# A change to a kernel

A Trainium2 kernel in Tile for eight cores. Each change is traced through the code before it is run; then its result is given, and at the end why.

## The inputs

From the reference program:

~~~python
D_MODEL = 1024
BATCH = 1
SEQ = 1024
DEPTH = 2
N_Q_A = 8
N_KV_A = 2
HEAD_DIM_A = 64
W_A = N_Q_A * HEAD_DIM_A
W_KV_A = N_KV_A * HEAD_DIM_A
WINDOW = 128
BLOCK = 128
N_HEADS_B = 4
HEAD_DIM_B = 128
W_B = N_HEADS_B * HEAD_DIM_B
N_HEADS_C = 4
DK_C = 128
DV_C = 256
WK_C = N_HEADS_C * DK_C
WV_C = N_HEADS_C * DV_C
GATE_RANK = 16
GATE_TEMP = 16.0
N_MEM = 256
N_HEADS_M = 4
HEAD_DIM_M = 128
W_M = N_HEADS_M * HEAD_DIM_M
CHUNK = 16
EPS = 1e-6
MASK_VALUE = -1e30
MIN_GATE = 1e-30
N_EVEN = (DEPTH + 1) // 2
N_ODD = DEPTH // 2
EVEN_SIZES = (W_A, W_KV_A, W_KV_A, W_A, W_B, W_B, W_B, W_B, W_B, W_M, W_M)
ODD_SIZES = (WK_C, WK_C, WV_C, WV_C, GATE_RANK, GATE_RANK, W_M, W_M)
EVEN_IN = sum(EVEN_SIZES)
ODD_IN = sum(ODD_SIZES)
MIX_EVEN = W_A + W_B + W_M
MIX_ODD = WV_C + W_M
kernel_name = "hybrid_bidir_swa_hgrn2_gla_mem"
_drawn_inputs = setup_float32
def setup_float32(seed: int = 0) -> dict:
    key = jax.random.key(0)
    ks = jax.random.split(key, 18)
    nrm = lambda k, shape, scale: jax.random.normal(k, shape, jnp.float32) * scale
    return {
        "x": nrm(ks[0], (BATCH, SEQ, D_MODEL), 1.0),
        "mem": nrm(ks[1], (BATCH, N_MEM, D_MODEL), 1.0),
        "norm_even": 1.0 + nrm(ks[2], (N_EVEN, D_MODEL), 0.02),
        "w_in_even": nrm(ks[3], (N_EVEN, D_MODEL, EVEN_IN), D_MODEL ** -0.5),
        "sink": nrm(ks[4], (N_EVEN, N_Q_A), 0.5),
        "lb_param": nrm(ks[5], (N_EVEN, 2, W_B), 0.5),
        "hgrn_norm": 1.0 + nrm(ks[6], (N_EVEN, W_B), 0.02),
        "w_out_even": nrm(ks[7], (N_EVEN, MIX_EVEN, D_MODEL), MIX_EVEN ** -0.5),
        "norm_odd": 1.0 + nrm(ks[8], (N_ODD, D_MODEL), 0.02),
        "w_in_odd": nrm(ks[9], (N_ODD, D_MODEL, ODD_IN), D_MODEL ** -0.5),
        "w_gate_up": nrm(ks[10], (N_ODD, 2, GATE_RANK, WK_C), GATE_RANK ** -0.5),
        "b_gate": nrm(ks[11], (N_ODD, 2, WK_C), 0.1),
        "gla_norm": 1.0 + nrm(ks[12], (N_ODD, WV_C), 0.02),
        "w_out_odd": nrm(ks[13], (N_ODD, MIX_ODD, D_MODEL), MIX_ODD ** -0.5),
        "mem_norm": 1.0 + nrm(ks[14], (D_MODEL,), 0.02),
        "w_mem_kv": nrm(ks[15], (DEPTH, D_MODEL, 2 * W_M), D_MODEL ** -0.5),
        "final_norm": 1.0 + nrm(ks[16], (D_MODEL,), 0.02),
    }
def setup_float32(seed=0):
    import zlib
    import numpy as np
    out = dict(_drawn_inputs(seed))
    spreads = {}
    factors = {'norm_even': 4.539,
     'sink': 8.0,
     'hgrn_norm': 6.768,
     'norm_odd': 3.461,
     'b_gate': 3.184,
     'gla_norm': 6.894,
     'mem_norm': 8.0,
     'final_norm': 2.858}
    for name, (base, spread) in spreads.items():
        noise = np.random.default_rng([zlib.crc32(name.encode()), seed]).standard_normal(out[name].shape)
        drawn = base * np.exp(spread * noise) if base else spread * noise
        out[name] = __import__('jax').numpy.asarray(drawn.astype(out[name].dtype))
    for name, factor in factors.items():
        out[name] = (out[name] * factor).astype(out[name].dtype)
    return out
def setup_inputs():
    return {k: jnp.asarray(v).astype(jnp.bfloat16) for k, v in setup_float32(0).items()}
~~~

## The kernel

This version passes the check below. Parts that the changes do not touch are left out, as marked.

~~~python
import numpy as np
from concourse import mybir, bass
from concourse.libnrt import (
    TRN2_NUM_CORES_PER_NODE,
    PhysicalAddress,
    get_dma_mask_from_physical,
    logical_to_physical_core_id,
)
from concourse.kernels.custom_comms.operand import DstId, remote_transfer
from concourse.kernels.custom_comms.mesh import tile_mesh_allgather_device
BF = mybir.dt.bfloat16
F32 = mybir.dt.float32
AF = mybir.ActivationFunctionType
ALU = mybir.AluOpType
AX = mybir.AxisListType
G8 = [list(range(8))]
NODE = TRN2_NUM_CORES_PER_NODE
NEG = -1e30
def input_shard_spec():
    return {}
def _phys(node_id_4):
    return [logical_to_physical_core_id(lg, node_id_4, trn_type="TRN2") for lg in range(NODE)]
# ... lines 23 to 43 left out
class Group:
    def __init__(self, tc, outs, n):
        self.tc, self.outs, self.n = tc, outs, n
        self.cm = tc.collective(replica_groups=G8, shared_outs=outs, sems=n + 1)
        self.cc = self.cm.__enter__()
        self.passed = self.cc.remote_sem_update_broadcast(self.cc.sems[n]).ins
    def send(self, i, targets, src_of, dst_of, engines=16, ns=None, wait=True):
        cc, tc = self.cc, self.tc
        same = _writes(0, targets, engines) == _writes(1, targets, engines)
        for arm in tc.SwitchCoreId([mybir.EngineType.Pool], n=NODE if same else 4 * NODE):
            rank, ws = _writes(arm.node_id_4 & 1, targets, engines)[arm.pa.phys]
            tr = []
            for t, pd, m in ws:
                pa = PhysicalAddress.from_phys(pd)
                tr.append(remote_transfer(
                    dst_ids=[DstId(rid=pa.rid, pnc=pa.pnc)], dma_engine_mask=m,
                    remote_sem=cc.sems[i].sem, src=src_of(rank, t), dst=dst_of(rank, t)))
            cc.remote_dma_fused(tr)
        if wait:
            self.wait(i, engines, ns)
    def wait(self, i, engines, ns=None):
        self.cc.wait_inc(self.cc.sems[i], engines, acquire=[self.outs[i]], expected_ns=ns)
# ... lines 66 to 84 left out
    def close(self, ns=None):
        self.cc.wait_inc(self.cc.sems[self.n], self.passed.remote_sem_inc(), acquire=[self.outs[-1]], expected_ns=ns)
        self.cm.__exit__(None, None, None)
def p2p(tc, outs, targets, src_of, dst_of, engines=16, ns=None):
    g = Group(tc, outs, 1)
    g.send(0, targets, src_of, dst_of, engines, ns)
    g.close()
def _half(r):
    return [r - r % 4 + j for j in range(4)]
def _masks():
    s = np.arange(32)[:, None]
    t = np.arange(32)[None, :]
    out = []
    for l in range(5):
        par = (s >> (l + 1)) == (t >> (l + 1))
        sb, tb = (s >> l) & 1, (t >> l) & 1
        out.append(par & (sb == 0) & (tb == 1))
        out.append(par & (sb == 1) & (tb == 0))
    out += [s == t, np.zeros((32, 32), bool)]
    m = np.stack(out, 1).astype(np.float32)
    return np.tile(m, (4, 1, 1)).reshape(128, 12 * 32)
def kernel(tc, ins, outs):
# ... lines 107 to 111 left out
    DBG = globals().get("DBG")
    def dbg(name, ap):
        if DBG is not None:
            d = nc.dram_tensor("dbg_" + name, list(ap.shape), ap.dtype)
            nc.sync.dma_start(out=d.ap() if hasattr(d, "ap") and callable(d.ap) else d[:], in_=ap)
# ... lines 117 to 133 left out
    with tc.sbuf_pool(name="sb", bufs=1) as sb, tc.sbuf_pool(name="wk", bufs=2) as wk, \
            tc.psum_pool(name="ps", bufs=1) as pp:
        nct = [0]
        def T(shape, dt=BF, pool=sb, **k):
            nct[0] += 1
            return pool.tile(shape, dt, name=f"t{nct[0]}", **k)
        def big():
            return pp.tile([128, 512], F32, name="psbig", tag="big", bufs=4)
        def trp():
            return pp.tile([128, 8, 128], BF, name="pstr", tag="tr", bufs=2)
        dma = nc.sync.dma_start
        mm = nc.tensor.matmul
        V = nc.vector
        ACT = nc.scalar.activation
        P = nc.gpsimd
# ... lines 149 to 161 left out
        def wload(dst, src, off, n):
            dma(out=dst, in_=src[:, bass.ds(off, n)].rearrange("(k p) n -> p k n", p=128))
# ... lines 164 to 207 left out
        wZ1 = T([128, 8, 416], BF, sb, tag="wZ")
# ... lines 209 to 230 left out
        def warm(n, cols=512):
            p = big()
            for _ in range(n):
                mm(p[:, 0:cols], lhsT=zt[:, 0:128], rhs=zt[:, 0:cols], start=True, stop=True)
        maskt = cb[:, 512:896].rearrange("p (l t) -> p l t", t=32)
        def rstd(ms, n, rmul=None):
            r = T([128, n], F32)
            v = T([128, n], F32)
            P.tensor_scalar(v[:], ms, 1e-6, None, op0=ALU.add)
            P.tensor_tensor(r[:], v[:], mhalf[:, 0:n], op=ALU.pow)
            if rmul is not None:
                V.tensor_tensor(r[:], r[:], rmul, op=ALU.mult)
            return r
# ... lines 244 to 249 left out
        ET = mybir.EngineType
        man0 = tc.manual_schedule(engines={ET.PE, ET.DVE, ET.Activation, ET.Pool})
        man0.__enter__()
        warm(12)
        pt = big()
        mm(pt[:, 0:18], lhsT=nrm[:], rhs=ident[0:18, 0:18], start=True, stop=True)
        V.tensor_copy(gcol[:], pt[:, 0:18])
        V.tensor_scalar(negb[:, 0:2], gcol[:, 16:18], -1.0, None, op0=ALU.mult)
        V.tensor_scalar(negb[:, 2:4], gcol[:, 16:18], 1.0 / 16, None, op0=ALU.mult)
        def hilo_t(src):
            p = trp()
            for k in range(8):
                nc.tensor.transpose(p[:, k, :], src[:, k * 128:(k + 1) * 128], ident)
            return p
        def act_pr(p, go):
            pr = T([128, 8, 128], F32, wk, tag="pr")
            for k in range(8):
                ACT(pr[:, k], p[:, k], AF.Copy, scale=gcol[:, go + k:go + k + 1])
            return pr
        def hilo(p, go, hi, lo):
            pr = act_pr(p, go)
            ACT(hi, pr[:], AF.Copy)
            return lambda: P.tensor_tensor(lo, pr[:], hi, op=ALU.subtract)
        def sumsq(src, dst):
            junk = T([128, 1024], BF, wk, tag="junk", bufs=1)
            ACT(junk[:], src, AF.Square, scale=1.0 / 32, accum_out=dst)
        def xstat_a(b0, b1):
            V.tensor_scalar(vx[:, b0:b1], ssx[:, b0:b1], 1e-6, None, op0=ALU.add)
            P.tensor_tensor(rx[:, b0:b1], vx[:, b0:b1], mhalf[:, b0:b1], op=ALU.pow)
        def xstat_b(b0, b1):
            for b in range(b0, b1):
                V.tensor_scalar(diag[:, b], ident, rx[:, b:b + 1], None, op0=ALU.mult)
        g8 = gcol[:, 0:8].unsqueeze(2).to_broadcast([128, 8, 128])
        xps = []
        for b in range(4):
            p = trp() if b < 2 else pp.tile([128, 8, 128], BF, name="pstr2", tag="lv", bufs=2)
# ... lines 286 to 294 left out
        def lo_of(b, pr):
            bl = slice(b * 128, (b + 1) * 128)
            P.tensor_tensor(xL[:, :, bl], pr[:], xT[:, :, bl], op=ALU.subtract)
        def v_lo(b):
            pr = T([128, 8, 128], F32, wk, tag="pr")
            V.tensor_tensor(pr[:], xps[b][:], g8, op=ALU.mult)
            lo_of(b, pr)
# ... lines 302 to 304 left out
        def proj_g(pairs, m, n=512, every=2048):
            p = big()
            nl = len(pairs)
            c = 0
            for i, (w, rhs) in enumerate(pairs):
                for k in range(8):
                    mm(p[0:m, 0:n], lhsT=w(k), rhs=rhs(k), start=(i == 0 and k == 0), stop=(i == nl - 1 and k == 7))
                    c += n
                    if c >= every and not (i == nl - 1 and k == 7):
                        c = 0
                        yield
            return p
        def now(gen):
            while True:
                try:
                    next(gen)
                except StopIteration as e:
                    return e.value
        def proj(w, m, rhs, n=512):
            return now(proj_g([(w, rhs)], m, n))
        def rowbc(b0, n, rB):
            p = big()
            mm(p[:, 0:n * 128], lhsT=onesf[:], rhs=diag[:, b0:b0 + n].rearrange("p b t -> p (b t)"), start=True, stop=True)
            ACT(rB, p[:, 0:n * 128], AF.Copy)
        rB = T([128, 640], F32, sb, tag="rB")
        rh = T([128, 5], F32)
        def split(p, n, mul, rb, hi, lo):
            f = T([128, 512], F32, wk, tag="spl")
            V.scalar_tensor_tensor(f[:, 0:n], p[:, 0:n], mul, rb, op0=ALU.mult, op1=ALU.mult)
            ACT(hi, f[:, 0:n], AF.Copy)
            P.tensor_tensor(lo, f[:, 0:n], hi, op=ALU.subtract)
        class Filler:
            def __init__(self, fns):
                def chain():
                    for f in fns:
                        yield from f()
                        yield
                self.it = chain()
            def step(self, n):
                for _ in range(n):
                    if next(self.it, self) is self:
                        return
        class Scan:
            def __init__(self, qraw, Qs, Ks, fs, ksum, dv):
                self.qraw, self.Qs, self.Ks, self.tots, self.ksum, self.dv = qraw, Qs, Ks, fs, ksum, dv
                self.msk = T([128, 11, 4, 32], BF, wk, tag="msk", bufs=1)
                self.lv = {}
                self.pend = None
                self.split, self.kpool, self.late = False, False, []
                self.W = T([128, 2, 16], F32, wk, tag="Wend", bufs=1)
            def small(self, slot, K, Q):
                t = slot // 4
                if t not in self.lv:
                    self.lv[t] = pp.tile([128, 4, 4, 32], F32, name="lv", tag="lv", bufs=2)
                for c in range(4):
                    for b in range(4):
                        o = c * 128 + b * 32
                        mm(self.lv[t][32 * b:32 * b + 32, slot % 4, c, :], lhsT=K[:, o:o + 32], rhs=Q[:, o:o + 32], start=True, stop=True)
                if slot % 4 == 3 or slot == 10:
                    self.pend = (t, 4 if t < 2 else 3)
            def masks(self):
                if self.pend is not None:
                    t, n = self.pend
                    self.pend = None
                    src, eng = self.lv[t], V
                    if self.split and t < 2:
                        src, eng = T([128, 4, 4, 32], BF, wk, tag=f"PTa{t}", bufs=1), P
                        ACT(src[:], self.lv[t][:], AF.Copy)
                    go = lambda: eng.tensor_tensor(self.msk[:, 4 * t:4 * t + n], src[:, 0:n],
                                                   maskt[:, 4 * t:4 * t + n, :].unsqueeze(2).to_broadcast([128, n, 4, 32]), op=ALU.mult)
                    if self.split and t < 2:
                        self.late.append(go)
                    else:
                        go()
            def level(self, l, d):
# ... lines 380 to 382 left out
                if l < 5:
                    self.small(2 * l + d, K, Q)
                    if l == 4 and d == 1:
                        self.small(10, self.ksum, self.qraw)
                elif l < 7:
                    if l == 5 and d == 0:
                        self.abig = pp.tile([128, 4, 128], F32, name="abig", tag="lv", bufs=2)
# ... lines 390 to 396 left out
                if l == 7:
                    if d == 0:
                        self.p7 = big()
                    for j in range(2):
                        se, te = (2 * j, 2 * j + 1) if d == 0 else (2 * j + 1, 2 * j)
                        mm(self.p7[:, (2 * d + j) * 128:(2 * d + j + 1) * 128], lhsT=K[:, se * 128:se * 128 + 128],
                           rhs=Q[:, te * 128:te * 128 + 128], start=True, stop=True)
                if l == 7 and d == 1:
                    self.A7 = T([128, 4, 128], BF, wk, tag="A7", bufs=1)
                    ACT(self.A7[:].rearrange("p a b -> p (a b)"), self.p7[:], AF.Copy)
                tv = t[:].rearrange("p (n two) -> p n two", two=2)
                nt = T([128, n2], F32, wk, tag=f"tot{l}_{d}", bufs=1)
# ... lines 409 to 415 left out
            def end_state(self, Vv):
                dv, Ks, tots, W = self.dv, self.Ks, self.tots, self.W
                n = tots[0].shape[1]
                V.tensor_copy(W[:, 0, n - 1:n], tabt[:, 4:5])
                V.tensor_copy(W[:, 1, 0:1], tabt[:, 5:6])
                for j in range(n - 2, -1, -1) if n <= 4 else ():
                    V.tensor_tensor(W[:, 0, j:j + 1], W[:, 0, j + 1:j + 2], tots[0][:, j + 1:j + 2], op=ALU.mult)
                if n > 4:
                    V.tensor_tensor_scan(W[:, 0, n - 2::-1], tots[0][:, n - 1:0:-1], onesf[:, 0:n - 1], tabt[:, 4:5], ALU.mult, ALU.mult)
                V.tensor_tensor_scan(W[:, 1, 1:n], tots[1][:, 0:n - 1], onesf[:, 0:n - 1], tabt[:, 5:6], ALU.mult, ALU.mult)
                Kc = [T([128, 512], BF, wk, tag=f"Kc{d}", bufs=1) for d in range(2)]
                for d in range(2):
                    (P if d and self.kpool else V).tensor_tensor(Kc[d][:].rearrange("p (n s) -> p n s", n=n), Ks[d][:].rearrange("p (n s) -> p n s", n=n),
                                    W[:, d, 0:n].unsqueeze(2).to_broadcast([128, n, 512 // n]), op=ALU.mult)
                yield
                ptr = big()
                for d in range(2):
                    for c in range(4):
                        mm(ptr[:, c * 128:(c + 1) * 128], lhsT=Kc[d][:, c * 128:(c + 1) * 128], rhs=ident, start=(d == 0 and c == 0), stop=(d == 1 and c == 3))
                KT = T([128, 4, 128], BF, wk, tag="KT", bufs=1)
                ACT(KT[:].rearrange("p a b -> p (a b)"), ptr[:], AF.Copy)
                yield
                u = big()
                for c in range(4):
                    mm(u[:, 0:dv], lhsT=KT[:, c, :], rhs=Vv[:, c, :], start=(c == 0), stop=(c == 3))
                snd = T([128, dv], BF, sb, tag="snd")
                ACT(snd[:], u[:, 0:dv], AF.Copy)
                if not hasattr(self, "R"):
                    self.open_remote()
                self.grp.send(0, lambda r: [r ^ 4], lambda r, t: snd[:], lambda r, t: self.R[:], 8, 3000)
                self.grp.close()
            def open_remote(self):
                self.R = T([128, self.dv], BF, sb, tag="R")
                self.grp = Group(tc, [self.R[:]], 1)
            def finish_levels(self):
                Ks, Qs, tots = self.Ks, self.Qs, self.tots
                self.p8 = [big(), big()]
                for d in range(2):
                    for j in range(2):
                        s0, t0 = (j, 256) if d == 0 else (2 + j, 0)
                        mm(self.p8[d][:, j * 256:(j + 1) * 256], lhsT=Ks[d][:, s0 * 128:s0 * 128 + 128], rhs=Qs[d][:, t0:t0 + 256], start=True, stop=True)
                ab = T([128, 2], F32, wk, tag="ab")
                V.tensor_tensor(ab[:, 0:1], tots[0][:, 0:1], tabt[:, 6:7], op=ALU.mult)
                V.tensor_tensor(ab[:, 1:2], tots[1][:, 1:2], tabt[:, 7:8], op=ALU.mult)
                Qc = self.Qc = [T([128, 512], BF, wk, tag=f"Qc{d}", bufs=1) for d in range(2)]
                A7 = self.A7
                A8 = T([128, 8, 128], BF, wk, tag="A8", bufs=1)
                ACT(A8[:, 0:4].rearrange("p a b -> p (a b)"), self.p8[0][:], AF.Copy)
                V.tensor_copy(A8[:, 4:8].rearrange("p a b -> p (a b)"), self.p8[1][:])
                for d, sl, sc in ((0, slice(0, 256), tabt[:, 5:6]), (0, slice(256, 512), ab[:, 0:1]),
                                  (1, slice(0, 256), ab[:, 1:2]), (1, slice(256, 512), tabt[:, 4:5])):
                    V.tensor_scalar(Qc[d][:, sl], Qs[d][:, sl], sc, None, op0=ALU.mult)
                self.off = {(0, 1): A7[:, 0], (2, 3): A7[:, 1], (1, 0): A7[:, 2], (3, 2): A7[:, 3],
                            (0, 2): A8[:, 0], (0, 3): A8[:, 1], (1, 2): A8[:, 2], (1, 3): A8[:, 3],
                            (2, 0): A8[:, 4], (2, 1): A8[:, 5], (3, 0): A8[:, 6], (3, 1): A8[:, 7]}
            def assemble(self):
                abig, msk = self.abig, self.msk
                for sl in range(11):
                    for b in range(4):
                        mm(abig[32 * b:32 * b + 32, :, 32 * b:32 * b + 32], lhsT=ident[:, 32 * b:32 * b + 32],
                           rhs=msk[:, sl], start=(sl == 0), stop=(sl == 10))
                self.A = T([128, 4, 128], BF, wk, tag="Acomb", bufs=1)
                ACT(self.A[:], abig[:], AF.Copy)
            def out_local(self, Vv, nears=(True, False), chunks=(0, 1, 2, 3)):
                dv, per = self.dv, 512 // self.dv
                if nears[0]:
                    self.pt = [big() for _ in range(4 // per)]
                self.po = [self.pt[c // per][:, (c % per) * dv:(c % per + 1) * dv] for c in range(4)]
                for near in nears:
                    for c in chunks:
                        for s in range(4):
                            if (s // 2 == c // 2) == near:
                                mm(self.po[c], lhsT=self.A[:, c, :] if s == c else self.off[(s, c)], rhs=Vv[:, s, :],
                                   start=(near and s % 2 == 0 and c % per == 0), stop=False)
            def out_remote(self, gate_of, mix_of, rscale):
                self.out_remote_mm()
                self.out_remote_norm(gate_of, mix_of, rscale)
            def out_remote_mm(self, chunks=(0, 1, 2, 3)):
                per = 512 // self.dv
                for c in chunks:
                    for d in range(2):
                        mm(self.po[c], lhsT=self.Qc[d][:, c * 128:(c + 1) * 128], rhs=self.R[:], start=False, stop=(d == 1 and c % per == per - 1))
            def out_remote_norm(self, gate_of, mix_of, rscale):
                dv = self.dv
                ss = T([128, 4], F32, wk, tag="ss4")
                for c in range(4):
                    junk = T([128, dv], BF, wk, tag="junk2")
                    ACT(junk[:], self.po[c], AF.Square, scale=dv ** -0.5, accum_out=ss[:, c:c + 1])
                for c0 in (0, 2):
                    r = rstd(ss[:, c0:c0 + 2], 2, None if rscale is None else rscale[:, c0:c0 + 2])
                    for c in (c0, c0 + 1):
                        V.scalar_tensor_tensor(mix_of(c), self.po[c], r[:, c - c0:c - c0 + 1], gate_of(c), op0=ALU.mult, op1=ALU.mult)
        def pv(PTs, Vs, n, gate, mix):
            p = big()
            ni = len(PTs)
            pvw = p[:, 0:ni * n].rearrange("p (i d) -> p i d", i=ni)
            for i in range(ni):
                for j in range(len(PTs[i])):
                    mm(pvw[:, i], lhsT=PTs[i][j], rhs=Vs[i][j], start=(j == 0), stop=(j == len(PTs[i]) - 1))
            yield
            V.tensor_tensor(mix, p[:, 0:ni * n].rearrange("p (i d) -> p i d", i=4), gate, op=ALU.mult)
        class MemAttn:
            SC = 128.0 ** -0.5
            def __init__(self, qs, l):
                self.qs, self.l, self.vm = qs, l, Vm[l]
                self.den = T([128, 4], F32, wk, tag="denm")
                self.PT = [None] * 4
                self.gd = T([128, 4, 128], F32, wk, tag="gdm", bufs=1)
            def scores(self, i2):
                p = big()
                pairs = [(0, 0)] if len(self.qs) == 1 else [(0, 0), (0, 1), (1, 0)]
                for i in range(2):
                    q0 = (i2 * 2 + i) * 128
                    for n, (a, c) in enumerate(pairs):
                        mm(p[:, i * 256:(i + 1) * 256], lhsT=self.qs[a][:, q0:q0 + 128], rhs=KmT[self.l][c][:], start=(n == 0), stop=(n == len(pairs) - 1))
                yield
                mx = T([128, 2], F32, wk, tag="mxm")
                V.reduce_max(mx[:], p[:].rearrange("p (i k) -> p i k", i=2), axis=AX.X)
                nm = T([128, 2], F32, wk, tag="nmm")
                V.tensor_scalar(nm[:], mx[:], -self.SC, None, op0=ALU.mult)
                yield
                Pm = T([128, 2, 256], BF, wk, tag="Pm")
                for i in range(2):
                    ACT(Pm[:, i], p[:, i * 256:(i + 1) * 256], AF.Exp, scale=self.SC, bias=nm[:, i:i + 1], accum_out=self.den[:, i2 * 2 + i:i2 * 2 + i + 1])
                yield
                t = trp()
                for i in range(2):
                    for mb in range(2):
                        nc.tensor.transpose(t[:, i * 2 + mb, :], Pm[:, i, mb * 128:(mb + 1) * 128], ident)
                PT = T([128, 4, 128], BF, wk, tag="PTm")
                ACT(PT[:], t[:, 0:4], AF.Copy)
                for i in range(2):
                    self.PT[i2 * 2 + i] = [PT[:, i * 2], PT[:, i * 2 + 1]]
            def prep(self, rscale, gate):
                rr = T([128, 4], F32, wk, tag="rr")
                V.reciprocal(rr[:], self.den[:])
                if rscale is not None:
                    V.tensor_tensor(rr[:], rr[:], rscale, op=ALU.mult)
                V.tensor_tensor(self.gd[:], gate, rr[:].unsqueeze(2).to_broadcast([128, 4, 128]), op=ALU.mult)
            def finish(self, mix):
                yield from pv(self.PT, [[self.vm[:, 0], self.vm[:, 1]]] * 4, 128, self.gd[:], mix)
        xr = lambda k: xT[:, k, 0:512]
        xl = lambda k: xL[:, k, 0:512]
        fpair = T([128, 2, 512], F32, sb, tag="fp")
        fs = [fpair[:, 0], fpair[:, 1]]
        zp = [big(), big()]
        def zmm(d, h):
            sl = slice(h * 256, (h + 1) * 256)
            for k in range(8):
                mm(zp[d][:, sl], lhsT=wZ[:, k, d * 128:(d + 1) * 128], rhs=xT[:, k, sl], start=(k == 0), stop=(k == 7))
# ... lines 566 to 581 left out
        for d in range(2):
            V.tensor_scalar(fs[d], fs[d], 1e-30, None, op0=ALU.max)
        pqb = proj(lambda k: wZ[:, k, 256:384], 128, xr)
        haloT = hilo_t(xb[:, 4])
        qs_ = T([128, 512], F32, wk, tag="spl")
# ... lines 587 to 592 left out
        for d in range(2):
            Q = T([128, 512], BF, sb, tag=f"Q{d}")
# ... lines 595 to 606 left out
        qAh, qAl = bun[:, 1536:2048], bun[:, 2048:2560]
        qMh, qMl = T([128, 512], BF, sb, tag="qM"), bun[:, 2560:3072]
        mT, mL = T([128, 8, 256]), T([128, 8, 256], BF, sb, tag="mL")
        rm = T([128, 2], F32)
# ... lines 611 to 615 left out
        def f_iB():
            for i2 in range(2):
                p = big()
                for i in (2 * i2, 2 * i2 + 1):
                    for k in range(8):
                        mm(p[:, (i % 2) * 128:(i % 2) * 128 + 128], lhsT=xT[:, k, i * 128:(i + 1) * 128], rhs=wV[:, k, 64:192], start=(k == 0), stop=(k == 7))
                yield
                for i in (2 * i2, 2 * i2 + 1):
                    ACT(V0[:, i], p[:, (i % 2) * 128:(i % 2) * 128 + 128], AF.Copy, scale=rh[:, i:i + 1])
        def f_halo_stat():
            xstat_b(4, 5)
            rowbc(4, 1, rB[:, 512:640])
            yield
        def f_bias():
            for e in range(2):
                b = T([128, 384])
                V.tensor_scalar(b[:], cb[:, 128:512], tabt[:, e:e + 1], None, op0=ALU.mult)
                ed = T([128, 2, 128])
                V.tensor_scalar(ed[:, 0], b[:, 0:128], tabt[:, 2:3], None, op0=ALU.add)
                V.tensor_scalar(ed[:, 1], b[:, 256:384], tabt[:, 3:4], None, op0=ALU.add)
                biasv.append((b, ed))
            V.tensor_copy(sk[:], sinkb[:])
            yield
        def two(c0):
            w = lambda k: wQ[:, k, c0:c0 + 128]
            return [(w, xr), (w, xl)]
        def f_qA():
            p = yield from proj_g(two(0), 128, 512, 1024)
            split(p, 512, 0.125, rB[:, 0:512], qAh, qAl)
        def f_kA():
            p = yield from proj_g(two(128), 128, 512, 1024)
            split(p, 512, 1.0, rB[:, 0:512], kAh[:, 128:640], kAl[:, 128:640])
        def f_kAh():
            w = lambda k: wQ[:, k, 128:256]
            p = yield from proj_g([(w, lambda k: xT[:, k, 512:640]), (w, lambda k: xL[:, k, 512:640])], 128, 128)
            split(p, 128, 1.0, rB[:, 512:640], kAh[:, 0:128], kAl[:, 0:128])
            P.tensor_copy(kAh[:, 640:768], kAh[:, 0:128])
            P.tensor_copy(kAl[:, 640:768], kAl[:, 0:128])
        def f_vA():
            p = big()
            for i in range(5):
                for k in range(8):
                    mm(p[:, i * 64:(i + 1) * 64], lhsT=xT[:, k, i * 128:(i + 1) * 128], rhs=wV[:, k, 0:64], start=(k == 0), stop=(k == 7))
                if i == 2:
                    yield
            yield
            for i in range(4):
                ACT(Va[:, i + 1], p[:, i * 64:(i + 1) * 64], AF.Copy, scale=rx[:, i:i + 1])
            ACT(Va[:, 0], p[:, 256:320], AF.Copy, scale=rx[:, 4:5])
            ACT(Va[:, 5], p[:, 256:320], AF.Copy, scale=rx[:, 4:5])
        def f_qM():
            p = yield from proj_g(two(256), 128)
            yield
            split(p, 512, 1.0, rB[:, 0:512], qMh[:], qMl)
        ssm = T([128, 2], F32)
        mlo = [None] * 2
        def mem_block(b):
            mlo[b] = hilo(hilo_t(memx[:, b]), 8, mT[:, :, b * 128:(b + 1) * 128], mL[:, :, b * 128:(b + 1) * 128])
        dgm = T([128, 2, 128], F32)
        def mem_stat_a():
            for b in range(2):
                sumsq(memx[:, b], ssm[:, b:b + 1])
        def mem_stat_p():
            v = T([128, 2], F32)
            P.tensor_scalar(v[:], ssm[:], 1e-6, None, op0=ALU.add)
            P.tensor_tensor(rm[:], v[:], mhalf[:, 0:2], op=ALU.pow)
        def mem_stat():
            for b in range(2):
                V.tensor_scalar(dgm[:, b], ident, rm[:, b:b + 1], None, op0=ALU.mult)
        def mem_bc():
            rmB = env["rmB"] = T([128, 256], F32)
            p = big()
            mm(p[:, 0:256], lhsT=onesf[:], rhs=dgm[:].rearrange("p b t -> p (b t)"), start=True, stop=True)
            ACT(rmB[:], p[:, 0:256], AF.Copy)
        def f_km(l):
            w = lambda k: wkm[:, k, l, :]
            mr, ml = lambda k: mT[:, k, :], lambda k: mL[:, k, :]
            p = yield from proj_g([(w, mr), (w, ml)] if l == 0 else [(w, mr)], 128, 256)
            kh = T([128, 256])
            if l == 0:
                kl = T([128, 256])
                split(p, 256, 1.0, env["rmB"][:], kh[:], kl[:])
                KmT.append([kh, kl])
            else:
                V.tensor_tensor(kh[:], p[:, 0:256], env["rmB"][:], op=ALU.mult)
                KmT.append([kh])
        def f_vm(l):
            p = big()
            for mb in range(2):
                for k in range(8):
                    mm(p[:, mb * 128:mb * 128 + 128], lhsT=mT[:, k, mb * 128:(mb + 1) * 128], rhs=wvm[:, k, l, :], start=(k == 0), stop=(k == 7))
            yield
            for mb in range(2):
                ACT(Vm[l][:, mb], p[:, mb * 128:mb * 128 + 128], AF.Copy, scale=rm[:, mb:mb + 1])
        def gate_into(dst, p, scale):
            tg = T([128, 384], F32, wk, tag="tg")
            ACT(tg[:], p[:, 0:384], AF.Tanh, scale=scale)
            V.scalar_tensor_tensor(dst, tg[:], 1.0, p[:, 0:384], op0=ALU.add, op1=ALU.mult)
        def f_gate0(i):
            p = big()
            for k in range(8):
                mm(p[:, 0:384], lhsT=xT[:, k, i * 128:(i + 1) * 128], rhs=wG[:, k, :], start=(k == 0), stop=(k == 7))
                if k == 4:
                    yield
            yield
            gate_into(gate0[:, i], p, rh[:, i:i + 1])
        def f_gB():
            P.tensor_tensor(gB[:], gate0[:, :, 128:256], hgb[:].unsqueeze(1).to_broadcast([128, 4, 128]), op=ALU.mult)
            yield
# ... lines 725 to 727 left out
        PTA = [None] * 4
        def f_attn(i):
# ... lines 730 to 765 left out
            PT = T([128, 6, 128], BF, wk, tag=f"PTa{i}", bufs=1)
            ACT(PT[:], t[:, 0:6], AF.Copy)
            PTA[i] = PT
        def f_attn_out():
# ... lines 770 to 783 left out
        sumsq(xb[:, 4], ssx[:, 4:5])
        ACT(wQ[:, :, 192:256], wQ[:, :, 128:192], AF.Copy)
        now(f_iB())
        warm(3)
        fm = Filler([f_qA, f_kA])
        es = Filler([lambda: S0.end_state(V0)])
        for slot in range(16):
            S0.masks()
            S0.level(slot // 2, slot % 2)
            if slot in (9, 12):
                es.step(1)
            if slot < 15:
                fm.step(2 if slot in (10, 13) else 1)
            if slot == 5:
                mem_stat_a()
            if slot == 7:
                xstat_a(4, 5)
            if slot == 12:
                xstat_b(4, 5)
                mem_stat()
            if slot == 8:
                mem_stat_p()
            if slot == 10:
                for go in S0.late:
                    go()
            if slot == 11:
                mem_block(0)
            if slot == 13:
                halo_lo()
            if slot == 14:
                S0.assemble()
        S0.finish_levels()
        rowbc(4, 1, rB[:, 512:640])
        fm.step(99)
        mem_bc()
        now(f_bias())
        now(f_kAh())
        now(f_vA())
        mlo[0]()
        wout1 = []
        def wout1_load(j, tg, after=None):
            w = T([128, 4, 1024], BF, sb, tag=tg)
            if after is not None:
                V.tensor_copy(w[0:1, 0, 0:1], after)
            dma(out=w[:], in_=ins["w_out_odd"][0, j * 512:(j + 1) * 512, :].rearrange("(k p) n -> p k n", p=128))
            wout1.append(w)
        wout1_load(0, "xb")
        wout1_load(1, "xL")
        class Exchange:
            def __init__(self, w, ktile, pieces):
                self.w, self.ktile, self.pieces, self.ps = w, ktile, pieces, None
                self.recv = [T([128, 4, len(qs) * 128], BF, sb, tag=f"recv{len(qs)}") for qs in pieces]
                self.grp = Group(tc, [t[:] for t in self.recv], len(pieces))
            def send(self, j, mix, ns, between=None):
                qs = self.pieces[j]
                nq = len(qs)
                recv = self.recv[j]
                snd = T([128, 4, nq * 128], BF, sb, tag=f"send{nq}")
                for h in range(2):
                    if between is not None and h:
                        between()
                    p = trp()
                    for i in (2 * h, 2 * h + 1):
                        for n, q in enumerate(qs):
                            nc.tensor.transpose(p[:, (i % 2) * nq + n, :], mix[:, i, q * 128:(q + 1) * 128], ident)
                    pw = p[:, 0:2 * nq].rearrange("p (i n) t -> p i (n t)", n=nq)
                    if h == 0:
                        ACT(snd[:, 0:2], pw, AF.Copy)
                    else:
                        V.tensor_copy(snd[:, 2:4], pw)
                self.go(j, snd, ns)
            def go(self, j, snd, ns):
                recv = self.recv[j]
                self.grp.send(j, _half, lambda r, t: snd[:, t % 4], lambda r, t: recv[:, r % 4], ns=ns)
            def project(self, j, last, ns=(0, 1)):
                recv, qs = self.recv[j], self.pieces[j]
                if self.ps is None:
                    self.ps = [pp.tile([128, 512], F32, name="pso", tag="lv", bufs=2) for _ in range(2)]
                for n in ns:
                    for c, (a, q) in enumerate(enumerate(qs)):
                        for r in range(4):
                            lm = mm(self.ps[n][:], lhsT=recv[:, r, a * 128:(a + 1) * 128], rhs=self.w(self.ktile(q, r))[:, n * 512:(n + 1) * 512],
                               start=(j == 0 and c == 0 and r == 0), stop=(last and c == len(qs) - 1 and r == 3))
                return lm
        def residual_norm(ps, mul, resid, xnew, gb, dst):
# ... lines 869 to 879 left out
            P.tensor_tensor(v[:], v[:], mhalf[:, 0:1], op=ALU.pow)
            ACT(dst[:, 0], xg[:], AF.Copy, scale=v[:, 0:1])
            V.scalar_tensor_tensor(dst[:, 1], xnew[:, sls[1]], v[:, 0:1], gb[:, sls[1]], op0=ALU.mult, op1=ALU.mult)
        A = [f_attn(i) for i in range(4)]
        gq = f_qM()
        M0[0] = MemAttn([qMh, qMl], 0)
        M0s = [M0[0].scores(i) for i in range(2)]
        def drain(g):
            for _ in g:
                pass
        def loc():
            S0.out_local(V0)
            S0.out_remote_mm()
        fo = f_attn_out()
        X = [[lambda: mem_block(1), lambda: mlo[1](), lambda: drain(gq)],
             [lambda: drain(f_gate0(0)), lambda: drain(f_km(0)), lambda: es.step(99)],
             [lambda: drain(f_gate0(1)), lambda: next(M0s[0]), lambda: drain(f_gate0(2)), lambda: next(M0s[0]), lambda: next(M0s[0])],
             [lambda: next(M0s[1]), lambda: next(M0s[1]), lambda: drain(f_gate0(3)), lambda: drain(f_gB()), lambda: next(fo),
              lambda: next(M0s[1]), loc]]
        for i in range(4):
            if i == 3:
                E0 = Exchange(lambda kt: wout0[:, kt], lambda q, r: q * 4 + r, [(0, 1), (2,)])
            next(A[i])
            next(A[i])
            for f in X[i]:
                f()
            if i < 3:
                drain(A[i])
        M0[0].prep(rx[:, 0:4], gate0[:, :, 256:384])
        S0.out_remote_norm(lambda c: gB[:, c], lambda c: mix0[:, c, 128:256], rx[:, 0:4])
        drain(A[3])
        now(f_vm(0))
        drain(M0s[0])
        next(fo)
        drain(M0s[1])
        drain(fo)
        mo = M0[0].finish(mix0[:, :, 256:384])
        next(mo)
        E0.send(0, mix0, 3000)
        drain(mo)
        now(f_km(1))
        E0.send(1, mix0, 3000)
        now(f_vm(1))
        E0.grp.close()
        E0.project(0, False)
        E0_last = E0.project(1, True)
        man0.__exit__(None, None, None)
        x2 = T([128, 1024], F32, sb, tag="mL")
# ... lines 928 to 935 left out
        for h in range(2):
# ... lines 937 to 939 left out
            if h == 0:
                V.tensor_copy(hSa[:], p[:, 0:4])
                G1.send(0, _half, lambda r, t: hSa[:], lambda r, t: hTa[:, r % 4], ns=4000)
            else:
                act_last = ACT(hSb[:, 0:4], p[:, 0:4], AF.Copy)
        p = big()
        for k in range(8):
            rt_last = mm(p[0:32, 0:128], lhsT=wZ1[:, k, 256:288], rhs=hSa[:, k] if k < 4 else hSb[:, k - 4], start=(k == 0), stop=(k == 7))
        V.tensor_copy(hSb[0:32, 4], p[0:32, 0:128])
        with tc.issue_after(act_last.ins):
            nc.scalar.preload_act_table_set("natural_log_exp_and_others")
        G1.send(1, _half, lambda r, t: hSb[:], lambda r, t: hTb[:, r % 4], ns=4000)
        G1.close()
        with tc.issue_after(rt_last.ins):
            warm(5)
        hr = lambda k: hTa[:, :, k, :] if k < 4 else hTb[:, :, k - 4, :]
        hk = lambda i, k: hTa[:, i, k, :] if k < 4 else hTb[:, i, k - 4, :]
        allo = T([128, 8, 1024], BF, sb, tag="wout")
        V.tensor_copy(allo[0:1, 0, 0:1], hTa[0:1, 0, 0, 0:1])
        wout1_load(2, "wo1c", hTa[0:1, 0, 0, 0:1])
        dma(out=allo[:].rearrange("p r f -> p (r f)"), in_=x[0].rearrange("(p a) d -> p (a d)", p=128))
        ET = mybir.EngineType
        man = tc.manual_schedule(engines={ET.PE, ET.DVE, ET.Activation, ET.Pool})
        man.__enter__()
        f2 = T([128, 2, 512], F32, sb, tag="fp")
        fs = [f2[:, d] for d in range(2)]
        ab = T([128, 2, 512], F32, wk, tag="pr")
        mn = T([128, 512], F32, wk, tag="spl")
        pk, pq = big(), big()
        pus = [pp.tile([128, 512], F32, name="pus", tag="lv", bufs=2) for _ in range(2)]
        def qk(h):
            for p, c0 in ((pk, 0), (pq, 128)):
                for k in range(4 * h, 4 * h + 4):
                    mm(p[:], lhsT=wZ1[:, k, c0:c0 + 128], rhs=hr(k), start=(k == 0), stop=(k == 7))
        qk(0)
        for d in range(2):
            mm(pus[d][:], lhsT=wup[:, d * 128:(d + 1) * 128], rhs=hTb[0:32, :, 4, :], start=True, stop=True)
        qk(1)
        qraw = T([128, 512], BF, sb, tag="qraw")
        ksum = T([128, 512], BF, sb, tag="ksum")
        Ks = [T([128, 512], BF, sb, tag=f"kk{d}") for d in range(2)]
        Qs = [T([128, 512], BF, sb, tag=f"Q{d}") for d in range(2)]
        ACT(ab[:, 0], pus[0][:], AF.Abs, bias=gcol[:, 16:17])
        V.tensor_scalar(mn[:], pus[1][:], negb[:, 1:2], None, op0=ALU.min)
        V.scalar_tensor_tensor(ab[:, 1], mn[:], 2.0, pus[1][:], op0=ALU.mult, op1=ALU.subtract)
        for d in range(2):
            ACT(ab[:, d], ab[:, d], AF.Exp, scale=-1.0 if d == 0 else 1.0, bias=0.0 if d == 0 else gcol[:, 17:18])
            ACT(ab[:, d], ab[:, d], AF.Ln, bias=1.0)
        V.scalar_tensor_tensor(ab[:, 0], pus[0][:], negb[:, 0:1], ab[:, 0], op0=ALU.min, op1=ALU.subtract)
        V.tensor_copy(Ks[0][:], pk[:])
        V.tensor_tensor(ab[:, 1], mn[:], ab[:, 1], op=ALU.subtract)
        for d in range(2):
            ACT(fs[d], ab[:, d], AF.Exp, scale=1.0 / 16.0, bias=negb[:, 2 + d:3 + d])
            V.scalar_tensor_tensor(Qs[d][:], pq[:], 128.0 ** -0.5, fs[d], op0=ALU.mult, op1=ALU.mult)
        ACT(Ks[1][:], pk[:], AF.Copy)
        ACT(ksum[:], pk[:], AF.Copy, scale=2.0)
        ACT(qraw[:], pq[:], AF.Copy, scale=128.0 ** -0.5)
        S1 = Scan(qraw, Qs, Ks, fs, ksum, 256)
        S1.split = S1.kpool = True
        V1 = T([128, 4, 256], BF, sb, tag="gdA")
        gate1 = T([128, 4, 256], BF, sb, tag="gate")
        gC = T([128, 4, 256], BF, sb, tag="rB")
        mix1 = T([128, 4, 256], BF, sb, tag="mix")
        qM1 = T([128, 512], BF, sb, tag="qM")
        def g_v(i2):
            p = big()
            for i in (2 * i2, 2 * i2 + 1):
                for k in range(8):
                    mm(p[:, (i % 2) * 256:(i % 2) * 256 + 256], lhsT=hk(i, k), rhs=wV1[:, k, :], start=(k == 0), stop=(k == 7))
                    if k == 3:
                        yield
                if i % 2 == 0:
                    yield
            ACT(V1[:, 2 * i2:2 * i2 + 2].rearrange("p i d -> p (i d)"), p[:], AF.Copy)
        def g_q():
            p = big()
            for k in range(8):
                mm(p[:], lhsT=wZ1[:, k, 288:416], rhs=hr(k), start=(k == 0), stop=(k == 7))
                if k % 2 and k < 7:
                    yield
            ACT(qM1[:], p[:], AF.Copy)
        def g_gate(i2):
            p = big()
            for i in (2 * i2, 2 * i2 + 1):
                for k in range(8):
                    mm(p[:, (i % 2) * 256:(i % 2) * 256 + 256], lhsT=hk(i, k), rhs=wG1[:, k, 0:256], start=(k == 0), stop=(k == 7))
                    if k == 3:
                        yield
                if i % 2 == 0:
                    yield
            ACT(gate1[:, 2 * i2:2 * i2 + 2].rearrange("p i d -> p (i d)"), p[:], AF.Silu)
            for i in (2 * i2, 2 * i2 + 1) if i2 else ():
                P.tensor_tensor(gC[:, i], gate1[:, i], glb[:], op=ALU.mult)
        SC = 128.0 ** -0.5
        denm = T([128, 4], F32, wk, tag="denm")
        rrm = T([128, 4], F32, wk, tag="rr")
        PTm = [None] * 2
        gMT = T([128, 512], F32, wk, tag="gdm", bufs=1)
        msnd = T([128, 4, 128], BF, sb, tag="send1")
        class Mem:
            def __init__(self):
                self.p, self.P, self.Pn, self.nm = [None] * 2, [None] * 2, [None] * 2, [None] * 2
            def scores(self, i2):
                p = self.p[i2] = big()
                for i in range(2):
                    q0 = (i2 * 2 + i) * 128
                    mm(p[:, i * 256:(i + 1) * 256], lhsT=qM1[:, q0:q0 + 128], rhs=KmT[1][0][:], start=True, stop=True)
            def softmax_v(self, i2):
                p = self.p[i2]
                mx = T([128, 2], F32, wk, tag="mxm")
                V.reduce_max(mx[:], p[:].rearrange("p (i k) -> p i k", i=2), axis=AX.X)
                nm = self.nm[i2] = T([128, 2], F32, wk, tag="nmm")
                V.tensor_scalar(nm[:], mx[:], -SC, None, op0=ALU.mult)
            def softmax_a(self, i2):
                p, nm = self.p[i2], self.nm[i2]
                Pm = self.P[i2] = T([128, 2, 256], F32, wk, tag="spl")
                for i in range(2):
                    ACT(Pm[:, i], p[:, i * 256:(i + 1) * 256], AF.Exp, scale=SC, bias=nm[:, i:i + 1], accum_out=denm[:, i2 * 2 + i:i2 * 2 + i + 1])
            def normalise(self, i2):
                sl = slice(2 * i2, 2 * i2 + 2)
                V.reciprocal(rrm[:, sl], denm[:, sl])
                Pn = self.Pn[i2] = T([128, 2, 256], BF, wk, tag="Pm")
                for i in range(2):
                    V.tensor_scalar(Pn[:, i], self.P[i2][:, i], rrm[:, 2 * i2 + i:2 * i2 + i + 1], 0.5, op0=ALU.mult, op1=ALU.mult)
            def transposes(self, i2):
                t = trp()
                for i in range(2):
                    for mb in range(2):
                        nc.tensor.transpose(t[:, mb * 2 + i, :], self.Pn[i2][:, i, mb * 128:(mb + 1) * 128], ident)
                PTm[i2] = T([128, 4, 128], BF, wk, tag="PTm")
                ACT(PTm[i2][:], t[:, 0:4], AF.Copy)
            def gate_mm(self):
                p = self.pg = big()
                for k in range(8):
                    mm(p[:], lhsT=wG1[:, k, 256:384], rhs=hr(k), start=(k == 0), stop=(k == 7))
            def gate_tanh(self):
                self.tg = T([128, 512], F32, wk, tag="spl")
                ACT(self.tg[:], self.pg[:], AF.Tanh, scale=0.5)
            def gate(self):
                V.scalar_tensor_tensor(gMT[:], self.tg[:], 1.0, self.pg[:], op0=ALU.add, op1=ALU.mult)
            def out_mm(self):
                p = self.po = big()
                for i2 in range(2):
                    for mb in range(2):
                        mm(p[:, i2 * 256:(i2 + 1) * 256], lhsT=Vm[1][:, mb], rhs=PTm[i2][:, 2 * mb:2 * mb + 2].rearrange("p i t -> p (i t)"), start=(mb == 0), stop=(mb == 1))
            def out(self):
                V.tensor_tensor(msnd[:].rearrange("p i t -> p (i t)"), self.po[:], gMT[:], op=ALU.mult)
        M = Mem()
        fm = Filler([lambda: g_v(0), lambda: g_v(1), lambda: g_gate(0), lambda: g_gate(1)])
        es = Filler([lambda: S1.end_state(V1)])
        fm.step(3)
        for slot in range(16):
            S1.masks()
            S1.level(slot // 2, slot % 2)
            if slot == 8:
                S1.open_remote()
            if slot in (9, 11, 12):
                es.step(1)
            if slot == 9:
                for go in S1.late:
                    go()
                for i in (0, 1):
                    P.tensor_tensor(gC[:, i], gate1[:, i], glb[:], op=ALU.mult)
            if slot < 15:
                fm.step(1)
            if slot == 14:
                S1.assemble()
        S1.finish_levels()
        S1.out_local(V1, (True,))
        E1 = Exchange(lambda kt: wout1[kt // 4][:, kt % 4], lambda q, r: (2 * r + q) if q < 2 else 8 + r, [(0, 1), (2,)])
        nc.scalar.preload_act_table_set("exp_and_others")
        for cs in ((0, 1), (2, 3)):
            S1.out_local(V1, (False,), cs)
            S1.out_remote_mm(cs)
        S1.out_remote_norm(lambda c: gC[:, c], lambda c: mix1[:, c], None)
        now(g_q())
        M.scores(0)
        M.softmax_v(0)
        def between():
            M.scores(1)
        E1.send(0, mix1, 3000, between)
        M.softmax_v(1)
        M.softmax_a(0)
        M.softmax_a(1)
        M.gate_mm()
        M.gate_tanh()
        for i2 in range(2):
            M.normalise(i2)
            M.transposes(i2)
        M.gate()
        E1.project(0, False, (0,))
        M.out_mm()
        M.out()
        E1.go(1, msnd, 3000)
        E1.project(0, False, (1,))
        E1.grp.close()
        E1.project(1, True)
        man.__exit__(None, None, None)
        x3 = T([128, 1024], F32, sb, tag="fp")
        yo = T([128, 2, 512], BF, sb, tag="memx")
        residual_norm(E1.ps, 1.0, x2, x3, fnb, yo)
        hv = [slice(0, 512), slice(512, 1024)]
        G2 = Group(tc, [allo[:, 1:4, hv[0]], allo[:, 4:8], allo[:, 1:4, hv[1]]], 3)
        yf = yo[:].rearrange("p n f -> p (n f)")
        G2.gather(yf, hv, lambda q: allo[:, q], ns=3500)
        dma(out=out[0, 0:128, :], in_=yf)
        for q0, q1, sl in ((1, 4, hv[0]), (4, 8, slice(0, 1024)), (1, 4, hv[1])):
            dma(out=out[0, q0 * 128:q1 * 128, sl].rearrange("(r p) f -> p r f", p=128), in_=allo[:, q0:q1, sl])
        G2.close()
~~~

## The check

Each version is built for the chip and then run in the instruction-level simulator with its race detector on. The run must end, and the outputs must be finite and agree with the reference within bounds. A version can fail by a data race, a semaphore race, a deadlock, NaN or inf, wrong values, a read of memory that it has not written, or a refusal by the build. The simulator fills memory that was never written with NaN and refuses most reads of bytes that still belong to an earlier tile. Tile gives a tile its slot at its first write; tiles of one tag take their slots in the order in which the code first writes them, while other ready work may be reordered; a deadlock over slots is found when the kernel is built. The race detector takes semaphore waits and drains, with what follows from them, as order. Queue order serves between TensorE's matmuls and transposes, except in the row-tile case below; on another engine it does not order a compute instruction's write after an earlier compute instruction's read, whatever the distance. It also counts as data races, when nothing orders them, two engines on one PSUM bank and 32-partition quadrant, reads included; two matmuls from different row tiles of one tiling mode into one bank and quadrant; and two Pool instructions in which different Q7 cores both read or both write the same 16 partitions, the cores being counted from each operand's start partition. A wait on an engine's compute instruction covers its earlier compute instructions. Most reads of SBUF or PSUM bytes last written under another tensor's name are refused, padding included.

## Change 1, to the kernel above

~~~diff
--- before.py
+++ after.py
@@ -447,13 +447,15 @@
             def open_remote(self):
                 self.R = T([128, self.dv], BF, sb, tag="R")
                 self.grp = Group(tc, [self.R[:]], 1)
-            def finish_levels(self):
+            def finish_levels(self, between=None):
                 Ks, Qs, tots = self.Ks, self.Qs, self.tots
                 self.p8 = [big(), big()]
                 for d in range(2):
                     for j in range(2):
                         s0, t0 = (j, 256) if d == 0 else (2 + j, 0)
                         mm(self.p8[d][:, j * 256:(j + 1) * 256], lhsT=Ks[d][:, s0 * 128:s0 * 128 + 128], rhs=Qs[d][:, t0:t0 + 256], start=True, stop=True)
+                    if between is not None and d == 0:
+                        between()
                 ab = T([128, 2], F32, wk, tag="ab")
                 V.tensor_tensor(ab[:, 0:1], tots[0][:, 0:1], tabt[:, 6:7], op=ALU.mult)
                 V.tensor_tensor(ab[:, 1:2], tots[1][:, 1:2], tabt[:, 7:8], op=ALU.mult)
@@ -971,7 +973,17 @@
             for p, c0 in ((pk, 0), (pq, 128)):
                 for k in range(4 * h, 4 * h + 4):
                     mm(p[:], lhsT=wZ1[:, k, c0:c0 + 128], rhs=hr(k), start=(k == 0), stop=(k == 7))
+        qM1 = T([128, 512], BF, sb, tag="qM")
+        def g_q():
+            p = big()
+            for k in range(8):
+                mm(p[:], lhsT=wZ1[:, k, 288:416], rhs=hr(k), start=(k == 0), stop=(k == 7))
+                if k == 2:
+                    yield
+            ACT(qM1[:], p[:], AF.Copy)
         qk(0)
+        gq1 = g_q()
+        next(gq1)
         for d in range(2):
             mm(pus[d][:], lhsT=wup[:, d * 128:(d + 1) * 128], rhs=hTb[0:32, :, 4, :], start=True, stop=True)
         qk(1)
@@ -1000,7 +1012,6 @@
         gate1 = T([128, 4, 256], BF, sb, tag="gate")
         gC = T([128, 4, 256], BF, sb, tag="rB")
         mix1 = T([128, 4, 256], BF, sb, tag="mix")
-        qM1 = T([128, 512], BF, sb, tag="qM")
         def g_v(i2):
             p = big()
             for i in (2 * i2, 2 * i2 + 1):
@@ -1011,13 +1022,6 @@
                 if i % 2 == 0:
                     yield
             ACT(V1[:, 2 * i2:2 * i2 + 2].rearrange("p i d -> p (i d)"), p[:], AF.Copy)
-        def g_q():
-            p = big()
-            for k in range(8):
-                mm(p[:], lhsT=wZ1[:, k, 288:416], rhs=hr(k), start=(k == 0), stop=(k == 7))
-                if k % 2 and k < 7:
-                    yield
-            ACT(qM1[:], p[:], AF.Copy)
         def g_gate(i2):
             p = big()
             for i in (2 * i2, 2 * i2 + 1):
@@ -1072,6 +1076,8 @@
                 p = self.pg = big()
                 for k in range(8):
                     mm(p[:], lhsT=wG1[:, k, 256:384], rhs=hr(k), start=(k == 0), stop=(k == 7))
+                    if k == 3:
+                        yield
             def gate_tanh(self):
                 self.tg = T([128, 512], F32, wk, tag="spl")
                 ACT(self.tg[:], self.pg[:], AF.Tanh, scale=0.5)
@@ -1085,7 +1091,7 @@
             def out(self):
                 V.tensor_tensor(msnd[:].rearrange("p i t -> p (i t)"), self.po[:], gMT[:], op=ALU.mult)
         M = Mem()
-        fm = Filler([lambda: g_v(0), lambda: g_v(1), lambda: g_gate(0), lambda: g_gate(1)])
+        fm = Filler([lambda: gq1, lambda: g_v(0), lambda: g_v(1), lambda: g_gate(0), lambda: g_gate(1)])
         es = Filler([lambda: S1.end_state(V1)])
         fm.step(3)
         for slot in range(16):
@@ -1098,40 +1104,39 @@
             if slot == 9:
                 for go in S1.late:
                     go()
+            if slot == 10:
                 for i in (0, 1):
                     P.tensor_tensor(gC[:, i], gate1[:, i], glb[:], op=ALU.mult)
             if slot < 15:
                 fm.step(1)
             if slot == 14:
                 S1.assemble()
-        S1.finish_levels()
+        S1.finish_levels(lambda: M.scores(0))
         S1.out_local(V1, (True,))
         E1 = Exchange(lambda kt: wout1[kt // 4][:, kt % 4], lambda q, r: (2 * r + q) if q < 2 else 8 + r, [(0, 1), (2,)])
         nc.scalar.preload_act_table_set("exp_and_others")
+        M.softmax_v(0)
         for cs in ((0, 1), (2, 3)):
             S1.out_local(V1, (False,), cs)
             S1.out_remote_mm(cs)
         S1.out_remote_norm(lambda c: gC[:, c], lambda c: mix1[:, c], None)
-        now(g_q())
-        M.scores(0)
-        M.softmax_v(0)
-        def between():
-            M.scores(1)
-        E1.send(0, mix1, 3000, between)
+        M.scores(1)
+        gm = M.gate_mm()
+        next(gm)
+        M.softmax_a(0)
+        E1.send(0, mix1, 3000)
+        drain(gm)
+        M.gate_tanh()
         M.softmax_v(1)
-        M.softmax_a(0)
         M.softmax_a(1)
-        M.gate_mm()
-        M.gate_tanh()
         for i2 in range(2):
             M.normalise(i2)
             M.transposes(i2)
         M.gate()
-        E1.project(0, False, (0,))
         M.out_mm()
         M.out()
         E1.go(1, msnd, 3000)
-        E1.project(0, False, (1,))
+        E1.project(0, False)
         E1.grp.close()
         E1.project(1, True)
         man.__exit__(None, None, None)
~~~

### Trace

1. The diff, hunk by hunk:
- `finish_levels(between=None)`: calls `between()` after the two `p8[0]` matmuls. Tag big, 4 banks.
- `g_q` and `qM1` move up: k 0..2 run after `qk(0)`, and the only yield is at k==2.
- The later `qM1` and `g_q` are deleted.
- `gate_mm` becomes a generator that yields at k==3.
- `fm` gets `lambda: gq1` at its front.
- The `gC[0,1]` products move from slot 9 to slot 10 of the scan loop.
- The tail is reordered: `scores(0)` in `finish_levels`, `softmax_v(0)` before the far products, `scores(1)`, half of `gate_mm` and `softmax_a(0)` before `E1.send(0)`, tanh before `softmax_a(1)`, and both halves of `project(0)` after `go(1)`. Tags big, spl, tr, lv, mxm, nmm.

2. Does the started generator work inside `Filler`? `yield from f()` with `f() = gq1` resumes after k==2, runs k 3..7 and the `ACT(qM1[:], ...)`, then the chain yields. That is one step. k 0..2 read `hTa`, which `qk(0)` reads as well; k 4..7 read `hTb`, which `qk(1)` reads before. The start flag is at k==0 only. Between the halves run `pus` and `qk(1)`, in other banks: `big()` and lv tiles each fill a 2 KiB bank, and by the Trainium skill (PSUM) `first_mm` clears only its own bank. The K=32 matmuls into `pus` share no bank with q, so no row-tile clash arises.

3. Filler counts. `g_v` and `g_gate` take 4 steps each (two yields for the even i, one for the odd i, one from the chain). Step 1 is q, 2-5 `g_v(0)`, 6-9 `g_v(1)`, 10-13 `g_gate(0)`, 14-17 `g_gate(1)`. `fm.step(3)` takes 1-3, and slot s takes step s+4. First trip, slot 0: step 4. Slot 5: step 9, V1 complete. Slot 9: step 13, `gate1[0,1]` written. Slot 13: step 17, everything done. Slot 14 finds the chain exhausted and returns.

4. Are `gate1[:, 0:2]` written before the Pool product? The Silu of `g_gate(0)` is emitted by the `fm.step(1)` of slot 9; the product now stands in slot 10, ahead of that slot's step. At slot 9 it would have read the tile too early, so the move is required, and it closes. `gC[2,3]` come in slot 13, after the Pool wait of slot 12's `grp.send`; that wait needs only `snd` and the partner core. `end_state` uses V1 in slot 12, seven slots after its last write.

5. Big tiles in first-write order: pk, pq, q, gv0, gv1, gg0, gg1 (slot 10), ptr (11), u (12), p7 (14), p8[0], sc0, p8[1], pt0, pt1, sc1, pg, po. At gv0 the live ones are pk, pq, q, gv0: four. gv1 needs one back, and pk, pq and q are read by instructions emitted before it. Around slots 11-12 the live ones are gg1 plus ptr or u.

6. The end of the sequence. p7 is read in slot 15 by the A7 copy. p8[0], sc0, p8[1] and pt0 then fill four. pt1 needs a p8 bank, freed by the A8 copy; near products read `A` and `A7` only, and the A8 copies wait for no later matmul. sc1 takes the other p8 bank. If slots went round strictly, sc1 would want sc0's bank, freed by `softmax_a(0)`; that waits for sc0 and `nm`, never for sc1.

7. pg is a fifth with sc0, pt0, pt1 and sc1 live. pt0 ends with the `scalar_tensor_tensor` of c=0,1 in `out_remote_norm`, whose inputs (`out_remote_mm`, Square, Pool pow, gC) precede pg on every queue. It comes free. po finds pt1's bank free.

8. Tag spl, two buffers: mn, Pm0, tg, Pm1. Previously the order was Pm0, Pm1, tg, and tg waited for Pm0. Now the Exp of `softmax_a(1)` opens the third tile while Pm0 and tg live. Can it deadlock? tg is released by `M.gate()`, behind `normalise(1)`, which needs Pm1; that path would be a cycle. Pm0 is released by `normalise(0)`, emitted after `softmax_a(1)` but on VectorE. It reads `denm[:, 0:2]` and Pm0, both from `softmax_a(0)`. `softmax_a(1)` writes `denm` columns 2 and 3, disjoint. VectorE ahead of it has `softmax_v(1)`, needing only sc1, and the `snd` copy, needing transposes of `mix1`. So Pm0 comes free first and Pm1 takes its slot. Only a dependency drawn on the whole `denm` tile would close a cycle; nothing printed shows one, and the Trainium skill does not say.

9. The split `gate_mm`. `next(gm)` does k 0..3 and `drain(gm)` k 4..7, before `gate_tanh` reads pg. Between them stand transposes into tr tiles. By the Trainium skill (PSUM) a transpose of 2-byte elements clears its own bank's bits; pg has a separate bank, so its partial sum survives. `drain` is defined earlier in the same function.

10. Two engines on one bank? sc0: `reduce_max` on VectorE, then Exp on ScalarE through `nm`, which depends on `mx`: ordered. sc1 is the same. pg: Tanh on ScalarE, then `gate` on VectorE through `tg`: ordered. pt is touched by Square, then by VectorE through `r`: ordered by the sums. `scores(0)` has its own bank beside p8[0] and p8[1].

11. `qM1` under tag qM replaces `qMh`, whose last readers were `M0.scores`, drained long before. Its only writer is the ScalarE copy of filler step 1; `scores(0)` and `scores(1)` read it after slot 15, and the tracked dependency carries the wait. mxm and nmm have two buffers for two uses, each written by `softmax_v`. Engines and memories of all moved instructions are unchanged: Pool still reads only SBUF.

12. Exchange. `send(0)` without `between` uses two tr tiles, then `transposes(0)` and `(1)` take them after the ScalarE and VectorE copies. The Pool order stays `send(0)` with its wait, then `go(1)`, then close; no increment moved between semaphores. `project(0)` with n=0,1 follows the wait of `send(0)`, starts each of two lv banks at c=0, r=0, and `project(1, True)` finishes them. abig and `lv[2]`, the earlier lv tiles, are read before. The sums are the same.

13. Activation tables: `softmax_a` and Tanh follow the `exp_and_others` preload; the Silus come before it. The Trainium skill (ScalarE) puts exp and tanh in that set.

14. Weighing: no order is lost and every tile has its writer first. The riskiest new access is the first write of Pm1 in `softmax_a(1)`, closed by `normalise(0)` reading only `denm[:, 0:2]` and Pm0; next is pg's bank, closed by `out_remote_norm`. The forecast is a pass, with a slot deadlock as the remaining chance.

Verdict before the run: it passes the check (chance of passing: 84 in 100).

### Result

The version passed the check.

## Why change 1 passed

A near version read memory that it had not written, or went out of bounds:

~~~text
concourse.bass_interp.WorkerFailure: Worker process crashed during simulation: 3 (exit code 1), 5 (exit code 1), 8 (exit code 1)
Worker 3 raised RuntimeError: Attempt to read data for sbuf tensor t199_4181 (id: 204) accessed memory that's potentially conflicting with
- t69_397 (line 139, id: 74)
(The other workers' errors are in this exception's `raised`, and on stderr.)
~~~

From that version to this one:

~~~diff
--- before.py
+++ after.py
@@ -1105,4 +1105,5 @@
                 for go in S1.late:
                     go()
+            if slot == 10:
                 for i in (0, 1):
                     P.tensor_tensor(gC[:, i], gate1[:, i], glb[:], op=ALU.mult)
~~~

The risky place is the Pool product `P.tensor_tensor(gC[:, i], gate1[:, i], glb[:], op=ALU.mult)` for i = 0 and 1. `gate1[:, 0:2]` is written by the Silu that ends `g_gate(0)`, and filler steps decide when that is traced. `g_v` and `g_gate` take four steps each, and slot s runs step s + 4.

In the kernel before the change, `g_gate(0)` ends at step 12, in slot 8, so a product in slot 9 comes after its writer. The change puts `gq1` first, which takes one step. The Silu now falls on step 13, in slot 9's `fm.step(1)`, and that call stands below the product's place. The line `if slot == 10:` puts the product behind its writer; the tracked dependency then supplies the wait.

The near version lacks only that line. Its product is traced before any write of that part of `gate1`. The message refuses a read through `t199_4181` of bytes that conflict with `t69_397`. It gives numbers only, so these are likely `gate1` and an earlier holder of those bytes, such as `gate0` under tag `gate`.

The deciding rule is that Tile draws a read after write only from a write traced earlier. The trace order comes from the code, the refusal of the read from the message. A chip run of the near version is not run.

The trace in hindsight. The forecast was right. Step 4 decided it, on step 3's recounted filler steps: the Silu is in slot 9's step, so the product had to move behind it, as it does in slot 10.

False: step 4, "after the Pool wait of slot 12's `grp.send`", and step 12, "`send(0)` with its wait, then `go(1)`". `wait_inc` as called here executes nothing and holds no engine; later accesses of the acquired buffers wait.

Step 14 ranks Pm1's slot as riskiest, though the near version failed at the product that step 4 closed. Step 8's doubt about dependencies on the whole `denm` tile is settled for the build and simulator: no cycle arose. Step 12 on `lv[2]` and `abig` leans partly on the left-out lines of `level`.

To carry over. When work is added at the front of a step-driven filler, recount the step at which each later generator makes its last write, and check that every reader placed at a fixed slot is still traced after it.
